# A change to a kernel

A Trainium2 kernel in Tile for eight cores. Each change is traced through the code before it is run; then its result is given, and at the end why.

## The inputs

From the reference program:

~~~python
D_MODEL = 1024
BATCH = 1
SEQ = 512
DEPTH = 2
GRID_W = 64
CTX_LEN = 256
CONV_WIDTH = 512
CONV_TAPS = 3
HG_WIDTH = 512
HG_HEADS = 4
HG_HEAD_DIM = HG_WIDTH // HG_HEADS
MIX_WIDTH = CONV_WIDTH + HG_WIDTH
PROJ_WIDTH = 3 * CONV_WIDTH + 5 * HG_WIDTH
PROJ_SPLITS = (CONV_WIDTH, 2 * CONV_WIDTH, 3 * CONV_WIDTH, 3 * CONV_WIDTH + HG_WIDTH, 3 * CONV_WIDTH + 2 * HG_WIDTH, 3 * CONV_WIDTH + 3 * HG_WIDTH, 3 * CONV_WIDTH + 4 * HG_WIDTH)
CTX_STATE_LO = 3 * CONV_WIDTH + HG_WIDTH
CTX_STATE_HI = 3 * CONV_WIDTH + 4 * HG_WIDTH
CHUNK = 16
N_GROUPS = 4
EXPERTS_PER_GROUP = 8
N_EXPERTS = N_GROUPS * EXPERTS_PER_GROUP
TOP_K = 2
D_EXPERT = 512
ROUTE_BLOCK = 128
N_MOD = 6
NORM_EPS = 1e-6
kernel_name = 'hybrid_conv_hgrn2_hmoe_dit'
_first_inputs = setup_float32
_narrow_inputs = setup_float32
~~~

The reference program's inputs, by name, type and shape, before any split over the cores:

~~~text
x: bfloat16 [1, 512, 1024]
c: bfloat16 [1, 1024]
ctx: bfloat16 [1, 256, 1024]
c_ctx: bfloat16 [1024]
norm_w: bfloat16 [2, 2, 1024]
w_ada: bfloat16 [2, 1024, 6144]
b_ada: bfloat16 [2, 6144]
w_in: bfloat16 [2, 1024, 4096]
conv_w: bfloat16 [2, 3, 512]
conv_norm_w: bfloat16 [2, 512]
hg_lb: bfloat16 [2, 2, 512]
hg_norm_w: bfloat16 [2, 128]
w_out: bfloat16 [2, 1024, 1024]
w_rg: bfloat16 [2, 1024, 4]
b_rg: bfloat16 [2, 4]
w_re: bfloat16 [2, 1024, 32]
b_re: bfloat16 [2, 32]
w_e_gu: bfloat16 [2, 32, 1024, 1024]
w_e_down: bfloat16 [2, 32, 512, 1024]
final_norm_w: bfloat16 [1024]
~~~

## The kernel

This version passes the check below. Parts that the changes do not touch are left out, as marked.

~~~python
import numpy as np
import ml_dtypes
import concourse.bass as bass
from concourse import mybir
F32 = mybir.dt.float32
BF = mybir.dt.bfloat16
U32 = mybir.dt.uint32
I32 = mybir.dt.int32
ACT = mybir.ActivationFunctionType
ALU = mybir.AluOpType
AX = mybir.AxisListType
DBG = None
NC = 8
GROUP = [list(range(NC))]
EPS = 1e-6
LOG_FLOOR = 2e-9
LEVELS = (64, 32, 16, 8)
NSET = 6
def input_shard_spec():
    A = ("core_a", "core_b", "hbm")
    return {
        "x": (None, A, None),
        "ctx": (None, A, None),
        "w_ada": (None, None, A),
        "b_ada": (None, A),
        "conv_w": (None, None, A),
        "hg_lb": (None, None, A),
        "w_e_gu": (None, A, None, None),
        "w_e_down": (None, A, None, None),
    }
def _const_tables():
# ... lines 32 to 34 left out
    W = np.zeros((n, 2, NSET, n), np.float32)
    for si, H in enumerate(LEVELS):
        m = (t // (2 * H)) * 2 * H + H
        up = t >= m
# ... lines 39 to 50 left out
    su = (tau < t).astype(np.float32)
    iota = np.broadcast_to(np.arange(n, dtype=np.float32)[None], (n, n))
    s = np.arange(n)[:, None]
    tt = (s // 32) * 32 + np.arange(32)[None, :]
# ... lines 55 to 65 left out
C_W = 0
C_WO = C_W + 2 * NSET * 128
C_SU = C_WO + 256
C_IOTA = C_SU + 128
C_MASK = C_IOTA + 128
C_ONES = C_MASK + 96
C_M128 = C_ONES + 128
C_CM = C_M128 + 128
C_END = C_CM + 128
R_FN = 0
R_HG = 8
R_CN = 10
R_LB = 18
R_CV = 20
R_C, R_CC, R_BA, R_NW = 0, 8, 16, 28
def kernel(tc, ins, outs):
# ... lines 82 to 84 left out
    V, S, G, T = nc.vector, nc.scalar, nc.gpsimd, nc.tensor
    def dbg(name, ap):
        if DBG is None:
            return
        sh = list(ap.shape)
        d = nc.dram_tensor("dbg_" + name, sh, ap.dtype)
        DBG.append("dbg_" + name)
        nc.sync.dma_start(out=d.ap() if hasattr(d, "ap") and callable(getattr(d, "ap")) else d[tuple(slice(None) for _ in sh)], in_=ap)
    from contextlib import ExitStack
    with ExitStack() as es:
        ET = mybir.EngineType
# ... lines 96 to 100 left out
        class _Cur:
            def tile(self, *a, **k):
                return self.cur.tile(*a, **k)
# ... lines 104 to 108 left out
        def ps(shape, dt=F32, name="ps"):
            return pp.tile(shape, dt, name=name, tag="ps")
        vca = ipool.tile([60, 128], BF, name="vca")
        vec = cpool.tile([32, 128], BF, name="vec")
        ca = cpool.tile([128, 256], BF, name="ca")
        cb = cpool.tile([128, C_END], BF, name="cb")
        xin = ipool.tile([96, 1024], BF, name="xin")
# ... lines 116 to 118 left out
        wada0 = ipool.tile([128, 8, 768], BF, name="wada0")
# ... lines 120 to 131 left out
        hv01 = cpool.tile([64, 2], F32, name="hv01")
        ident = ca[:, 0:128]
        ones = cb[:, C_ONES:C_ONES + 128]
        def load_win(l, gate=None):
            w = wpool.tile([128, 8, 640], BF, name="win", tag="win")
            if gate is not None:
                gate(w[:, 0, 128:129])
            src = ins["w_in"][l].rearrange("(kt p) c -> p kt c", p=128)
            for dst, sec in ((128, 4), (192, 5)):
                nc.sync.dma_start(out=w[:, :, dst:dst + 64], in_=src[:, :, bass.ds(pid * 64 + sec * 512, 64)])
            nc.sync.dma_start(out=w[:, :, 256:384], in_=src[:, :, bass.ds((pid // 2) * 128 + 6 * 512, 128)])
            def rest(secs, gate=None):
                if gate is not None:
                    gate(w[:, 0, 0:1])
                for dst, sec in secs:
                    nc.sync.dma_start(out=w[:, :, dst:dst + 64], in_=src[:, :, bass.ds(pid * 64 + sec * 512, 64)])
            return w, rest
        W_Q, W_C = ((0, 3), (64, 3)), ((384, 0), (448, 7), (512, 1), (576, 2))
        def load_wout(l, gate=None):
            wr = wpool.tile([128, 4, 1024], BF, name="wor", tag="wor")
            wc = wpool.tile([128, 4, 1024], BF, name="woc", tag="woc")
# ... lines 153 to 156 left out
            wr36 = wpool.tile([128, 8, 36], BF, name="wr36", tag="wr36")
            nc.sync.dma_start(out=wr36[:, :, 0:4], in_=ins["w_rg"][l].rearrange("(kt p) c -> p kt c", p=128))
            nc.sync.dma_start(out=wr36[:, :, 4:36], in_=ins["w_re"][l].rearrange("(kt p) c -> p kt c", p=128))
            wrf = wpool.tile([128, 8, 36], F32, name="wrf", tag="wrf")
            brf = wpool.tile([128, 36], BF, name="brf", tag="brf")
            nc.sync.dma_start(out=brf[:, 0:4], in_=ins["b_rg"][l:l + 1, :].broadcast_to([128, 4]))
            nc.sync.dma_start(out=brf[:, 4:36], in_=ins["b_re"][l:l + 1, :].broadcast_to([128, 32]))
            return wr, wc, wrf, brf, wr36
        def load_expert(l, e, p, gate=None, later=None):
            gu = p.tile([128, 8, 1024], BF, name="gu", tag="gu", bufs=3 if p is epool else 1)
            dn = p.tile([128, 4, 1024], BF, name="dn", tag="dn", bufs=3 if p is epool else 1)
# ... lines 168 to 171 left out
            def rest():
                nc.sync.dma_start(out=dn[:], in_=ins["w_e_down"][l, e].rearrange("(kt p) c -> p kt c", p=128))
# ... lines 174 to 180 left out
        def late_loads():
            nc.sync.dma_start(out=hv01[:], in_=hdram[bass.ds(pid, 1), :].broadcast_to([64, 2]))
            nc.sync.dma_start(out=vec[R_FN:R_FN + 8, :], in_=ins["final_norm_w"].rearrange("(a p) -> a p", p=128))
            nc.sync.dma_start(out=vec[R_HG:R_HG + 2, :], in_=ins["hg_norm_w"][:, :])
            nc.sync.dma_start(out=vec[R_CN:R_CN + 8, :], in_=ins["conv_norm_w"].rearrange("l (r p) -> (l r) p", p=128))
            nc.sync.dma_start(out=vec[R_LB:R_LB + 2, :].rearrange("l (d c) -> l d c", d=2), in_=ins["hg_lb"].rearrange("d l c -> l d c"))
            nc.sync.dma_start(out=vec[R_CV:R_CV + 6, 0:64], in_=ins["conv_w"].rearrange("l t c -> (l t) c"))
        vap = ps([128, 60], BF)
        T.transpose(vap[:], vca[:], ca[0:60, 0:60])
        vat = cpool.tile([128, 60], F32, name="vat")
        V.tensor_copy(vat[:], vap[:])
        sc = cpool.tile([128, 8, 2], BF, name="sc")
        S.activation(sc[:], vat[:, R_C:R_C + 16].rearrange("p (v k) -> p k v", v=2), ACT.Silu)
        def ada(l, w):
            mine = cpool.tile([128, 12], F32, name="mine", tag="mine", bufs=2)
            p_ = ps([128, 6, 2])
            for j in range(6):
                for kt in range(8):
                    T.matmul(p_[:, j, :], lhsT=w[:, kt, j * 128:j * 128 + 128], rhs=sc[:, kt, :], start=(kt == 0), stop=(kt == 7))
            V.tensor_tensor(mine[:].rearrange("p (j v) -> p j v", v=2), p_[:], vat[:, R_BA + 6 * l:R_BA + 6 * l + 6].unsqueeze(2).broadcast_to([128, 6, 2]), op=ALU.add)
            return mine
        allm = [cpool.tile([128, 8, 12], F32, name="allm", tag="allm%d" % l) for l in range(2)]
        xT = cpool.tile([128, 8, 96], F32, name="xT")
# ... lines 204 to 207 left out
        epst = cpool.tile([128, 1], F32, name="epst")
# ... lines 209 to 215 left out
        def expand(l):
            al = allm[l][:].rearrange("p r (j v) -> p (r j) v", v=2)
            mods = {m: al[:, 8 * m:8 * m + 8, :] for m in (2, 5)}
            for i, (ms, mc) in enumerate(((0, 1), (3, 4))):
                a1 = cpool.tile([128, 8, 2], F32, name="a1", tag="a1_%d" % i, bufs=2)
                nw = vat[:, R_NW + 16 * l + 8 * i:R_NW + 16 * l + 8 * i + 8].unsqueeze(2).broadcast_to([128, 8, 2])
                V.scalar_tensor_tensor(a1[:], al[:, 8 * mc:8 * mc + 8, :], 1.0, nw, op0=ALU.add, op1=ALU.mult)
                mods["A%d" % i] = a1[:]
                mods["B%d" % i] = al[:, 8 * ms:8 * ms + 8, :]
            return mods
        def halves(nt):
            return [(0, 0, 64)] + ([(1, 64, 96)] if nt == 96 else [])
        def mtt(dst, src, mod, nt, op, k0=0, k1=8):
            for v, c0, c1 in halves(nt):
                V.tensor_tensor(dst[:, :, c0:c1], src[:, :, c0:c1], mod[:, k0:k1, v:v + 1].broadcast_to([128, k1 - k0, c1 - c0]), op=op)
        def rstd_of(ssps, dst):
            lnv = pool.tile(list(dst.shape), F32, name="lnv", tag="lnv%d" % dst.shape[-1])
            S.activation(lnv[:], ssps, ACT.Ln, bias=epst[0:dst.shape[0], :])
            S.activation(dst, lnv[:], ACT.Exp, scale=-0.5)
        def norm_stats(nt):
            S.preload_act_table_set("natural_log_exp_and_others")
            sq = pool.tile([128, 8, nt], BF, name="sq", tag="sq")
            S.activation(sq[:], xT[:, :, 0:nt], ACT.Square)
            p_ = ps([128, nt])
            for dt in range(8):
                T.matmul(p_[:], lhsT=ca[:, 128:256], rhs=sq[:, dt, :], start=(dt == 0), stop=(dt == 7))
            r = pool.tile([128, nt], F32, name="rstd", tag="rstd%d" % nt)
            rstd_of(p_[:], r[:])
            return r
        def normmod(mods, i, nt, dst, dstb):
            xn = pool.tile([128, 8, nt], F32, name="xn", tag="xn")
            r = norm_stats(nt)
            mtt(xn[:], xT[:, :, 0:nt], mods["A%d" % i], nt, ALU.mult)
            if i == 0:
                S.preload_act_table_set("silu_and_others")
            V.tensor_tensor(xn[:], xn[:], r[:].unsqueeze(1).broadcast_to([128, 8, nt]), op=ALU.mult)
            if dst is not None:
                mtt(dst, xn[:], mods["B%d" % i], nt, ALU.add)
                S.copy(dstb, dst)
            else:
                mtt(dstb, xn[:], mods["B%d" % i], nt, ALU.add)
        def mixer(l, every, early, mid):
            last = l == 1
            w = win[l]
            ntk = 64 if last else 96
            groups = ("lat",) if last else ("lat", "ctx")
            send = pool.tile([128, 8, 2, ntk], BF, name="send", tag="send")
            def tok_rhs(g, kt):
                return every[0][:, kt] if g == "lat" else every[1][:, kt]
            def tile_lhs(ti, kt):
                if ti < 4:
                    return every[0][:, kt, 2 * ti:2 * ti + 2, :]
                return every[1][:, kt, 4 * (ti - 4):4 * (ti - 4) + 4, :]
            lgf = pool.tile([128, 6, 128], BF, name="lgf", tag="lgf")
            kt_ = pool.tile([128, 6, 128], BF, name="ktok", tag="ktok")
            vt_ = pool.tile([128, 6, 128], BF, name="vtok", tag="vtok")
            th = pool.tile([128, 6, 128], F32, name="th", tag="th")
            for pr in (2, 0, 1):
                p_ = ps([128, 2, 256])
                for j in range(2):
                    for kt in range(8):
                        T.matmul(p_[:, j, :], lhsT=tile_lhs(2 * pr + j, kt), rhs=w[:, kt, 128:384], start=(kt == 0), stop=(kt == 7))
                thp = th[:, 2 * pr:2 * pr + 2, :]
                S.activation(thp, p_[:, :, 0:128], ACT.Tanh, scale=0.5)
                kd = kt_[:, 2 * pr:2 * pr + 2, :]
                if not last:
                    V.tensor_scalar(kd, thp, -0.5, 0.5, op0=ALU.mult, op1=ALU.add)
                    V.tensor_scalar(thp, thp, 1.0, 2 * LOG_FLOOR, op0=ALU.add, op1=ALU.max)
                else:
                    hl = lbrow[:, 1:2, :].broadcast_to([128, 2, 128])
                    V.scalar_tensor_tensor(kd, thp, 1.0, hl, op0=ALU.subtract, op1=ALU.mult)
                    V.scalar_tensor_tensor(thp, thp, 1.0, hl, op0=ALU.add, op1=ALU.mult)
                    V.tensor_tensor(thp, lbrow[:, 0:1, :].broadcast_to([128, 2, 128]), thp, op=ALU.subtract)
                    V.tensor_scalar(thp, thp, LOG_FLOOR, None, op0=ALU.max)
                V.tensor_copy(vt_[:, 2 * pr:2 * pr + 2, :], p_[:, :, 128:256])
            qc = pool.tile([128, 768], BF, name="qc", tag="qc")
            kc = pool.tile([128, 768], BF, name="kc", tag="kc")
            gpos = {"lat": (0, 512), "ctx": (512, 256)}
            tiles = (0, 1, 2, 3) if last else (0, 1, 2, 3, 4, 5)
            nkc = 128 * len(tiles)
            for g in groups:
                o, n = gpos[g]
                p_ = ps([128, n])
                for kt in range(8):
                    T.matmul(p_[:], lhsT=w[:, kt, 0:128], rhs=tok_rhs(g, kt), start=(kt == 0), stop=(kt == 7))
                sq = pool.tile([128, n], F32, name="sigq", tag="sigq")
                S.activation(sq[:], p_[:], ACT.Tanh, scale=0.5)
                V.scalar_tensor_tensor(qc[:, o:o + n], sq[:], 1.0, p_[:], op0=ALU.add, op1=ALU.mult)
            pk = ps([128, 6, 128], BF)
            for ti in tiles:
                T.transpose(pk[:, ti, :], kt_[:, ti, :], ident)
            V.tensor_copy(kc[:, 0:nkc], pk[:, 0:len(tiles), :].rearrange("p t c -> p (t c)"))
            S.preload_act_table_set("natural_log_exp_and_others")
            S.activation(lgf[:], th[:], ACT.Ln, scale=1.0 if last else 0.5)
            p1t, p2t, pct, sct, Pt = {}, {}, {}, {}, {}
            def gate_mm(g):
                o, n = gpos[g]
                p1 = ps([128, n])
                for kt in range(8):
                    T.matmul(p1[:], lhsT=w[:, kt, 384:512], rhs=tok_rhs(g, kt), start=(kt == 0), stop=(kt == 7))
                p1s = pool.tile([128, n], F32, name="p1s", tag="p1s" + g)
                V.tensor_copy(p1s[:], p1[:])
                p1t[g] = p1s
            def gate_act(g):
                o, n = gpos[g]
                c0, c1 = (0, 64) if g == "lat" else (64, 96)
                p1 = p1t[g]
                sg = pool.tile([128, n], F32, name="sigg", tag="sigq")
                S.activation(sg[64:128, :], p1[64:128, :], ACT.Tanh, scale=0.5)
                V.scalar_tensor_tensor(send[64:128, :, 0, c0:c1], sg[64:128, :].rearrange("p (r t) -> p r t", r=8), 1.0, p1[64:128, :].rearrange("p (r t) -> p r t", r=8), op0=ALU.add, op1=ALU.mult)
            def conv_mm(g):
                o, n = gpos[g]
                p2 = ps([128, n])
                for kt in range(8):
                    T.matmul(p2[:], lhsT=w[:, kt, 512:640], rhs=tok_rhs(g, kt), start=(kt == 0), stop=(kt == 7))
                p2t[g] = p2
            def conv_u(g):
                o, n = gpos[g]
                p2 = p2t[g]
                hvs = pool.tile([64, n], F32, name="hvs", tag="sigq")
                V.tensor_copy(hvs[:], p2[64:128, :])
                if g == "lat":
                    V.tensor_tensor(upl[:, 1:9, 1:65], p2[0:64, :].rearrange("p (r t) -> p r t", r=8), hvs[:].rearrange("p (r t) -> p r t", r=8), op=ALU.mult)
                else:
                    V.tensor_tensor(upc[:, 1:257], p2[0:64, :], hvs[:], op=ALU.mult)
            def taps(g):
                o, n = gpos[g]
                pc = ps([64, n])
                if g == "lat":
                    tp = [(upl[:, 1:9, 1:65], 4), (upl[:, 1:9, 0:64], 0), (upl[:, 1:9, 2:66], 1), (upl[:, 0:8, 1:65], 2), (upl[:, 2:10, 1:65], 3)]
                else:
                    tp = [(upc[:, 1:257], 4), (upc[:, 0:256], 5), (upc[:, 2:258], 6)]
                for i, (ap, di) in enumerate(tp):
                    T.matmul(pc[:], lhsT=dgs[l][:, di, :], rhs=ap, start=(i == 0), stop=(i == len(tp) - 1))
                pct[g] = pc
            def conv_out(g):
                o, n = gpos[g]
                c0, c1 = (0, 64) if g == "lat" else (64, 96)
                pc = pct[g]
                V.tensor_tensor(send[0:64, :, 0, c0:c1], pc[:].rearrange("p (r t) -> p r t", r=8), p1t[g][0:64, :].rearrange("p (r t) -> p r t", r=8), op=ALU.mult)
            if last:
                gate_mm("lat")
            mid()
            big = pool.tile([128, 6144], BF, name="big", tag="big")
            E = big[:, 0:3072].rearrange("p (s t c) -> p s t c", t=6, s=4)
            ED = big[:, 3072:4608].rearrange("p (a t c) -> p a t c", a=2, t=6)
            EN = big[:, 4608:5376].rearrange("p (t c) -> p t c", t=6)
            KO = big[:, 5376:6144].rearrange("p (t c) -> p t c", t=6)
            for ti in (tiles if last else (4, 5, 0, 1, 2, 3)):
                pl = ps([128, 512])
                pd = ps([128, 256])
                for d in range(2):
                    lh = lgf[:, ti, d * 64:d * 64 + 64]
                    base = C_W + d * NSET * 128
                    T.matmul(pl[d * 64:d * 64 + 64, :], lhsT=lh, rhs=cb[:, base:base + 512], start=True, stop=True)
                    T.matmul(pd[d * 64:d * 64 + 64, :], lhsT=lh, rhs=cb[:, base + 512:base + 768], start=True, stop=True)
                S.activation(E[:, :, ti, :], pl[:].rearrange("p (s c) -> p s c", s=4), ACT.Exp)
                S.activation(ED[:, :, ti, :], pd[:].rearrange("p (a c) -> p a c", a=2), ACT.Exp)
                S.activation(EN[:, ti, :], pd[:, 0:128], ACT.Exp, scale=-1.0)
            early()
            QD = pool.tile([128, 768], BF, name="QD", tag="QD")
            KD = pool.tile([128, 768], BF, name="KD", tag="KD")
            QI = pool.tile([128, 768], BF, name="QI", tag="QI")
            def products(g, X):
                o, n = gpos[g]
                t0, nt = o // 128, n // 128
                q3 = qc[:, o:o + n].rearrange("p (t c) -> p t c", c=128)
                k3 = kc[:, o:o + n].rearrange("p (t c) -> p t c", c=128)
                for si, H in enumerate(LEVELS):
                    def half(ap, par):
                        return ap.rearrange("p t (b two h) -> p (t b) two h", two=2, h=H)[:, :, par, :]
                    for d, rows in ((0, slice(0, 64)), (1, slice(64, 128))):
                        for (dst, src, par) in ((QL, q3, 1 - d), (KL, k3, d)):
                            X.tensor_tensor(half(dst[rows, si, t0:t0 + nt, :], par), half(src[rows], par), half(E[rows, si, t0:t0 + nt, :], par), op=ALU.mult)
                X.tensor_tensor(QD[:, o:o + n], qc[:, o:o + n], ED[:, 0, t0:t0 + nt, :].rearrange("p t c -> p (t c)"), op=ALU.mult)
                X.tensor_tensor(KD[:, o:o + n], kc[:, o:o + n], EN[:, t0:t0 + nt, :].rearrange("p t c -> p (t c)"), op=ALU.mult)
                X.tensor_tensor(QI[:, o:o + n], qc[:, o:o + n], ED[:, 1, t0:t0 + nt, :].rearrange("p t c -> p (t c)"), op=ALU.mult)
            if not last:
                products("ctx", G)
            forder = [4, 5, 0, 1, 2, 3]
            border = [5, 4, 3, 2, 1, 0]
            pt = ps([128, 6])
            for i in range(6):
                T.matmul(pt[0:64, i:i + 1], lhsT=lgf[:, forder[i], 0:64], rhs=ones[:, 0:1], start=True, stop=True)
                T.matmul(pt[64:128, i:i + 1], lhsT=lgf[:, border[i], 64:128], rhs=ones[:, 0:1], start=True, stop=True)
            dch = pool.tile([128, 6], F32, name="dch", tag="dch")
            S.activation(dch[:], pt[:], ACT.Exp)
            eo = pool.tile([128, 6, 128], BF, name="eo", tag="eo")
            for d in range(2):
                p_ = ps([128, 6, 64])
                T.matmul(p_[:], lhsT=cb[:, C_WO + d * 128:C_WO + d * 128 + 128], rhs=lgf[:, :, d * 64:d * 64 + 64], start=True, stop=True)
                S.activation(eo[:, :, d * 64:d * 64 + 64], p_[:], ACT.Exp)
            S.preload_act_table_set("silu_and_others")
            for g in groups:
                if not (last and g == "lat"):
                    gate_mm(g)
            for g in groups:
                conv_mm(g)
            products("lat", V)
            V.tensor_tensor(KO, eo[:], kt_[:], op=ALU.mult)
            for g in groups:
                conv_u(g)
            for g in groups:
                gate_act(g)
            def states():
                if not last:
                    G.memset(Sb[0:64, 4, :], 0.0)
                    G.memset(Sb[64:128, 5, :], 0.0)
                stp = None
                p_ = ps([128, 512])
                pn = ps([128, 128])
                pv = [p_[:, 128 * i:128 * i + 128] for i in range(4)] + [pn[:]]
                for i in range(5):
                    T.matmul(pv[i][0:64, :], lhsT=KO[:, forder[i], 0:64], rhs=vt_[:, forder[i], :], start=True, stop=True)
                    T.matmul(pv[i][64:128, :], lhsT=KO[:, border[i], 64:128], rhs=vt_[:, border[i], :], start=True, stop=True)
                for i in range(5):
                    st = pool.tile([128, 128], F32, name="st", tag="st", bufs=3)
                    if stp is None:
                        V.tensor_copy(st[:], pv[i])
                    else:
                        V.scalar_tensor_tensor(st[:], stp[:], dch[:, i:i + 1], pv[i], op0=ALU.mult, op1=ALU.add)
                    if forder[i + 1] in tiles:
                        G.tensor_copy(Sb[0:64, forder[i + 1], :], st[0:64, :])
                    if border[i + 1] in tiles:
                        G.tensor_copy(Sb[64:128, border[i + 1], :], st[64:128, :])
                    stp = st
            def scores(g):
                o, n = gpos[g]
                t0, nt = o // 128, n // 128
                poff = ps([128, n])
                pf, pb, p8 = ps([128, nt, 32]), ps([128, nt, 32]), ps([128, nt, 32])
                for j in range(nt):
                    ti = t0 + j
                    c = j * 128
                    T.matmul(poff[:, c:c + 128], lhsT=KL[:, 0, ti, :], rhs=QL[:, 0, ti, :], start=True, stop=False, skip_group_check=True)
                    for b in range(2):
                        sl = slice(64 * b, 64 * b + 64)
                        T.matmul(poff[sl, c + 64 * b:c + 64 * b + 64], lhsT=KL[:, 1, ti, sl], rhs=QL[:, 1, ti, sl], start=False, stop=False, skip_group_check=True)
                    for b in range(4):
                        sl = slice(32 * b, 32 * b + 32)
                        T.matmul(poff[sl, c + 32 * b:c + 32 * b + 32], lhsT=KL[:, 2, ti, sl], rhs=QL[:, 2, ti, sl], start=False, stop=(b == 3), skip_group_check=True)
                    for b in range(4):
                        sl = slice(32 * b, 32 * b + 32)
                        T.matmul(p8[sl, j, :], lhsT=KL[:, 3, ti, sl], rhs=QL[:, 3, ti, sl], start=True, stop=True)
                    for b in range(4):
                        sl = slice(32 * b, 32 * b + 32)
                        cs = slice(o + c + 32 * b, o + c + 32 * b + 32)
                        T.matmul(pf[sl, j, :], lhsT=KD[0:64, cs], rhs=QD[0:64, cs], start=True, stop=True)
                        T.matmul(pb[sl, j, :], lhsT=KD[64:128, cs], rhs=QD[64:128, cs], start=True, stop=True)
                sct[g] = (poff, pf, pb, p8)
            def weights(g):
                o, n = gpos[g]
                nt = n // 128
                poff, pf, pb, p8 = sct[g]
                P = pool.tile([128, nt, 128], BF, name="P", tag="P" + g)
                po3 = poff[:].rearrange("p (t c) -> p t c", c=128)
                S.activation(P[:], po3, ACT.Copy)
                c3 = pool.tile([128, 3, nt, 32], F32, name="c3", tag="c3")
                c1 = pool.tile([128, nt, 32], F32, name="c1", tag="c1")
                for mi, src in enumerate((pf, pb, p8)):
                    m_ = cb[:, C_MASK + 32 * mi:C_MASK + 32 * mi + 32].unsqueeze(1).broadcast_to([128, nt, 32])
                    V.tensor_tensor(c3[:, mi], src[:], m_, op=ALU.mult)
                V.tensor_tensor(c1[:], c3[:, 0], c3[:, 1], op=ALU.add)
                V.tensor_tensor(c1[:], c1[:], c3[:, 2], op=ALU.add)
                for b in range(4):
                    sl = slice(32 * b, 32 * b + 32)
                    V.tensor_tensor(P[sl, :, sl], po3[sl, :, sl], c1[sl], op=ALU.add)
                Pt[g] = P
            def outs_(g):
                o, n = gpos[g]
                t0, nt = o // 128, n // 128
                P = Pt[g]
                po = ps([128, n])
                for j in range(nt):
                    ti = t0 + j
                    T.matmul(po[:, j * 128:j * 128 + 128], lhsT=vt_[:, ti, :], rhs=P[:, j, :], start=True, stop=False)
                    T.matmul(po[:, j * 128:j * 128 + 128], lhsT=Sb[:, ti, :], rhs=QI[:, ti * 128:ti * 128 + 128], start=False, stop=True)
                c0, c1_ = (0, 64) if g == "lat" else (64, 96)
                S.activation(send[:, :, 1, c0:c1_], po[:].rearrange("p (r t) -> p r t", r=8), ACT.Copy, scale=0.5)
            Sb = pool.tile([128, 6, 128], BF, name="Sb", tag="Sb")
            if last:
                scores("lat")
                states()
                taps("lat")
                weights("lat")
                conv_out("lat")
                outs_("lat")
            else:
                scores("ctx")
                scores("lat")
                weights("ctx")
                states()
                taps("lat")
                taps("ctx")
                weights("lat")
                outs_("ctx")
                conv_out("lat")
                conv_out("ctx")
                outs_("lat")
            return send
        def combine(l, rx, wo, mods, nt):
            wr, wc, wrf, brf, wr36 = wo
            V.tensor_copy(wrf[:], wr36[:])
            o = pool.tile([128, 4, nt], F32, name="osum", tag="osum")
            rv = rx[:].rearrange("p (h two) a t -> p h two a t", two=2)
            V.tensor_tensor(o[:], rv[:, :, 0, 1, 0:nt], rv[:, :, 1, 1, 0:nt], op=ALU.add)
            sqo = pool.tile([128, 4, nt], BF, name="sqo", tag="sqo")
            S.activation(sqo[:], o[:], ACT.Square)
            sqc = pool.tile([128, 8, nt], BF, name="sqc", tag="sqc")
            S.activation(sqc[0:64], rx[0:64, :, 0, 0:nt], ACT.Square)
            p_ = ps([128, 4, nt])
            T.matmul(p_[:], lhsT=cb[:, C_M128:C_M128 + 128], rhs=sqo[:], start=True, stop=True)
            p2 = ps([64, nt])
            for r in range(8):
                T.matmul(p2[:], lhsT=cb[0:64, C_CM:C_CM + 64], rhs=sqc[0:64, r, :], start=(r == 0), stop=(r == 7))
            rso = pool.tile([128, 4, nt], F32, name="rso", tag="rso")
            rsc = pool.tile([64, nt], F32, name="rsc", tag="rsc")
            rstd_of(p_[:], rso[:])
            rstd_of(p2[:], rsc[:])
            yr = pool.tile([128, 4, nt], BF, name="yr", tag="yr")
            yc = pool.tile([128, 4, nt], BF, name="yc", tag="yc")
            V.tensor_tensor(o[:], o[:], rso[:], op=ALU.mult)
            V.scalar_tensor_tensor(yr[0:64], o[0:64], vt[0:64, R_HG + l:R_HG + l + 1], rv[64:128, :, 0, 0, 0:nt], op0=ALU.mult, op1=ALU.mult)
            V.scalar_tensor_tensor(yr[64:128], o[64:128], vt[64:128, R_HG + l:R_HG + l + 1], rv[64:128, :, 1, 0, 0:nt], op0=ALU.mult, op1=ALU.mult)
            for b in range(2):
                V.tensor_tensor(yc[64 * b:64 * b + 64], rv[0:64, :, b, 0, 0:nt], rsc[:].unsqueeze(1).broadcast_to([64, 4, nt]), op=ALU.mult)
            for hf in range(2):
                p_ = ps([128, 4, 128])
# ... lines 544 to 549 left out
                tm = pool.tile([128, 4, nt], F32, name="tm", tag="tm", bufs=2)
                mtt(tm[:], p_[:, :, 0:nt], mods[2], nt, ALU.mult, hf * 4, hf * 4 + 4)
                V.tensor_tensor(xT[:, hf * 4:hf * 4 + 4, 0:nt], xT[:, hf * 4:hf * 4 + 4, 0:nt], tm[:], op=ALU.add)
        iota32 = cpool.tile([128, 32], F32, name="iota32")
        Lg = cpool.tile([128, 8], F32, name="Lg")
        V.memset(Lg[:], -3e38)
        def route(l, h2f, wo, nt, hs):
# ... lines 557 to 560 left out
            Le = pool.tile([nt, 32], F32, name="Le", tag="Le")
            V.tensor_tensor(Lg[0:nt, 0:4], p_[:, 0:4], brf[0:nt, 0:4], op=ALU.add)
            V.tensor_tensor(Le[:], p_[:, 4:36], brf[0:nt, 4:36], op=ALU.add)
            g8 = pool.tile([nt, 8], F32, name="g8", tag="g8")
            gi = pool.tile([nt, 8], U32, name="gi", tag="gi")
            V.max(g8[:], Lg[0:nt, :])
            V.max_index(gi[:], g8[:], Lg[0:nt, :])
            sm = pool.tile([nt, 16], F32, name="sm", tag="sm")
            V.tensor_copy(sm[:, 0:1], gi[:, 0:1])
            V.tensor_scalar(sm[:, 1:2], g8[:, 0:1], -1.0, None, op0=ALU.mult)
            eg = pool.tile([nt, 4], F32, name="eg", tag="eg")
            S.activation(eg[:], Lg[0:nt, 0:4], ACT.Exp, bias=sm[:, 1:2], accum_out=sm[:, 2:3])
            V.reciprocal(sm[:, 3:4], sm[:, 2:3])
            oh = pool.tile([nt, 4], F32, name="oh", tag="oh")
            V.tensor_scalar(oh[:], iota32[0:nt, 0:4], sm[:, 0:1], -1e30, op0=ALU.not_equal, op1=ALU.mult)
            Lm = pool.tile([nt, 4, 8], F32, name="Lm", tag="Lm")
            V.tensor_tensor(Lm[:], Le[:].rearrange("p (g e) -> p g e", g=4), oh[:].unsqueeze(2).broadcast_to([nt, 4, 8]), op=ALU.add)
            m8 = pool.tile([nt, 8], F32, name="m8", tag="m8")
            mi = pool.tile([nt, 8], U32, name="mi", tag="mi")
            lm = Lm[:].rearrange("p g e -> p (g e)")
            V.max(m8[:], lm)
            V.max_index(mi[:], m8[:], lm)
            V.tensor_copy(sm[:, 4:6], mi[:, 0:2])
            V.tensor_scalar(sm[:, 6:7], m8[:, 0:1], -1.0, None, op0=ALU.mult)
            S.activation(sm[:, 7:8], m8[:, 1:2], ACT.Exp, bias=sm[:, 6:7])
# ... lines 586 to 589 left out
            ga = pool.tile([nt, 32], F32, name="ga", tag="ga")
            gb = pool.tile([nt, 32], F32, name="gb", tag="gb")
# ... lines 592 to 594 left out
        iotap = cpool.tile([128, 1], F32, name="iotap")
        io32 = cb[:, C_IOTA:C_IOTA + 128]
        NS = 3
        def plan(l, gall, nt, mp):
            mg = pool.tile([nt, 8, 4], F32, name="mg", tag="mg")
            V.tensor_copy(mg[:], gall[:, :, bass.ds(pid * 4, 4)])
            sel = pool.tile([nt, 8, 4], BF, name="sel", tag="sel")
            V.tensor_scalar(sel[:], mg[:], 0.0, None, op0=ALU.not_equal)
            pz = ps([nt, 8, 4])
            T.matmul(pz[:], lhsT=cb[0:nt, C_SU:C_SU + nt], rhs=sel[:], start=True, stop=False, skip_group_check=True)
            for r in range(7):
                T.matmul(pz[:, r + 1:8, :], lhsT=ones[0:nt, 0:nt], rhs=sel[:, r:r + 1, :].broadcast_to([nt, 7 - r, 4]), start=False, stop=(r == 6), skip_group_check=True)
            pcn = ps([128, 4])
            for r in range(8):
                T.matmul(pcn[:], lhsT=ones[0:nt, 0:128], rhs=sel[:, r, :], start=(r == 0), stop=(r == 7))
            ci = pool.tile([128, 4], I32, name="ci", tag="ci")
            V.tensor_scalar(ci[:], pcn[:], 127.0, None, op0=ALU.add)
            V.tensor_scalar(ci[:], ci[:], 7, None, op0=ALU.arith_shift_right)
            xe = pool.tile([128, 4], F32, name="xe", tag="xe")
            V.tensor_scalar(xe[:], ci[:], -1.0, 0.0, op0=ALU.add, op1=ALU.max)
            bend = pool.tile([128, 5], F32, name="bend", tag="bend")
# ... lines 616 to 618 left out
            pos = pool.tile([nt, 8, 4], F32, name="pos", tag="pos")
            V.tensor_copy(pos[:], pz[:])
            pd = pool.tile([nt, 8, 4], I32, name="pd", tag="pd")
            V.tensor_copy(pd[:], pz[:])
            V.tensor_scalar(pd[:], pd[:], 7, None, op0=ALU.arith_shift_right)
            pdf = pool.tile([nt, 8, 4], F32, name="pdf", tag="pdf")
# ... lines 625 to 627 left out
            V.tensor_scalar(pos[:], pos[:], -1.0, None, op0=ALU.add)
            e4 = io32[0:nt, 0:4].unsqueeze(1).broadcast_to([nt, 8, 4])
            spill = pool.tile([nt, 8, 4], F32, name="spill", tag="spill")
            V.tensor_scalar(spill[:], pdf[:], 0.0, None, op0=ALU.is_gt)
            off = pool.tile([nt, 4], F32, name="off", tag="off")
            V.tensor_tensor(off[:], bend[0:nt, 0:4], io32[0:nt, 0:4], op=ALU.subtract)
            V.tensor_scalar(off[:], off[:], 3.0, None, op0=ALU.add)
            blk = pool.tile([nt, 8, 4], F32, name="blk", tag="blk")
            V.tensor_tensor(blk[:], pdf[:], off[:].unsqueeze(1).broadcast_to([nt, 8, 4]), op=ALU.add)
            V.tensor_tensor(blk[:], blk[:], spill[:], op=ALU.mult)
            V.tensor_tensor(blk[:], blk[:], e4, op=ALU.add)
            B = pool.tile([nt, 8, 4, 128], BF, name="Boh", tag="Boh")
            posb = pool.tile([nt, 32], BF, name="posb", tag="posb")
            V.tensor_copy(posb[:], pos[:].rearrange("p r e -> p (r e)"))
            Bv = B[:].rearrange("p r e c -> p (r e) c")
            for h in range(4):
                V.tensor_tensor(Bv[:, 8 * h:8 * h + 8, :], io32[0:nt].unsqueeze(1).broadcast_to([nt, 8, 128]), posb[:, 8 * h:8 * h + 8].unsqueeze(2).broadcast_to([nt, 8, 128]), op=ALU.is_equal)
            A = pool.tile([nt, 32, 4, 16], BF, name="Aoh", tag="Aoh")
            V.tensor_tensor(A[:, :, 3, :], io32[0:nt, 0:16].unsqueeze(1).broadcast_to([nt, 32, 16]), blk[:].rearrange("p r e -> p (r e)").unsqueeze(2).broadcast_to([nt, 32, 16]), op=ALU.is_equal)
            S.activation(A[:, :, 0, :], A[:, :, 3, :], ACT.Copy, scale=iotap[0:nt])
            V.tensor_tensor(A[:, :, 2, :], A[:, :, 3, :], mg[:].rearrange("p r e -> p (r e)").unsqueeze(2).broadcast_to([nt, 32, 16]), op=ALU.mult)
            V.tensor_tensor(A[:, :, 1, :], A[:, :, 3, :], rofc[l][0:nt].unsqueeze(2).broadcast_to([nt, 32, 16]), op=ALU.mult)
            pt = ps([128, 64])
            for i in range(32):
                T.matmul(pt[:], lhsT=B[:, i // 4, i % 4, :], rhs=A[:, i].rearrange("p a b -> p (a b)"), start=(i == 0), stop=(i == 31))
            em = pool.tile([128, 3, 16], F32, name="em", tag="em")
            for e in range(3):
                V.tensor_scalar(em[:, e, :], io32[:, 0:16], bend[:, e + 1:e + 2], None, op0=ALU.is_ge)
            ireg = mp.tile([128, 32], I32, name="ireg", tag="ireg")
            bf = pool.tile([128, 16], F32, name="bf", tag="bf")
# ... lines 658 to 666 left out
            nm = pool.tile([128, 4], F32, name="nm", tag="nm")
# ... lines 668 to 672 left out
            tf = mp.tile([128, 4, 16], F32, name="tf", tag="tf")
            V.tensor_copy(tf[:], pt[:].rearrange("p (a b) -> p a b", b=16))
            tk = pool.tile([128, 16], F32, name="tk", tag="tk")
            V.tensor_tensor(tk[:], tf[:, 0, :], tf[:, 1, :], op=ALU.add)
            tok = mp.tile([128, 16], U32, name="tok", tag="tok")
            V.tensor_copy(tok[:], tk[:])
            dum = pool.tile([128, 1], F32, name="dum", tag="dum")
            V.tensor_scalar(dum[:], iotap[:], float(8 * nt), None, op0=ALU.add)
            un = pool.tile([128, 16], F32, name="un", tag="un")
            V.tensor_scalar(un[:], tf[:, 3, :], 0.0, dum[:], op0=ALU.is_equal, op1=ALU.mult)
            sidx = mp.tile([128, 16], U32, name="sidx", tag="sidx")
            V.tensor_tensor(sidx[:], un[:], tk[:], op=ALU.add)
            return tok, sidx, tf[:, 2, :], ireg
        def gather(h2d, tokc):
            xr = pool.tile([128, 1024], BF, name="xr", tag="rows", bufs=5)
            G.indirect_dma_start(out=xr[:], out_offset=None, in_=h2d[:, :], in_offset=bass.IndirectOffsetOnAxis(ap=tokc, axis=0))
            p_ = ps([128, 8, 128], BF)
            for k in range(8):
                T.transpose(p_[:, k, :], xr[:, k * 128:k * 128 + 128], ident)
            return p_
        def scatter(part, sidc, Y):
            G.indirect_dma_start(out=part[:, :], out_offset=bass.IndirectOffsetOnAxis(ap=sidc, axis=0), in_=Y[:], in_offset=None, compute_op=ALU.add)
        def block(l, h2d, part, tokc, sidc, gate, gu, dn):
            p_ = gather(h2d, tokc)
            xs = pool.tile([128, 8, 128], BF, name="yb", tag="rows", bufs=5)
            V.tensor_copy(xs[:], p_[:])
            pa = ps([128, 512])
            pu = ps([128, 512])
            for h, pp_ in enumerate((pa, pu)):
                for kt in range(8):
                    T.matmul(pp_[:], lhsT=xs[:, kt, :], rhs=gu[:, kt, 512 * h:512 * h + 512], start=(kt == 0), stop=(kt == 7))
            ht = pool.tile([128, 4, 512], BF, name="hT", tag="hT")
# ... lines 705 to 711 left out
            Y = pool.tile([128, 1024], BF, name="Y", tag="rows", bufs=5)
# ... lines 713 to 718 left out
        def moe(l, h2d, part, tabs, nt, ex, done, mp, gathered):
# ... lines 720 to 726 left out
            def dyn(eng, e, ap):
                return ap.shape_from_register(eng.shape_register(e))
            xs = pool.tile([128, 4, 8, 512], BF, name="xs", tag="xs")
            sa = [pool.tile([128, 512], BF, name="sa", tag="sa%d" % i) for i in range(2)]
            su = [pool.tile([128, 512], BF, name="su", tag="su%d" % i) for i in range(2)]
# ... lines 732 to 740 left out
            def scat(j, src):
                p_ = ps([128, 8, 128], BF)
                for k in range(8):
                    T.transpose(p_[:, k, :], src[:, k, :], ident)
                Y = pool.tile([128, 1024], BF, name="Y", tag="rows", bufs=5)
                pf_ = p_[:].rearrange("p k c -> p (k c)")
                S.activation(Y[:, 0:512], pf_[:, 0:512], ACT.Copy, scale=gate[:, j:j + 1])
                V.tensor_scalar(Y[:, 512:1024], pf_[:, 512:1024], gate[:, j:j + 1], None, op0=ALU.mult)
                scatter(part, sidx[:, j:j + 1], Y)
            def up(e):
                gu, dn = ex[e]
                hT = pool.tile([128, 4, 512], BF, name="hT", tag="hT")
                for ft in range(4):
                    pa, pu = ps([128, 512]), ps([128, 512])
                    for h, pp_ in enumerate((pa, pu)):
                        for kt in range(8):
                            T.matmul(dyn(T, e, pp_[:]), lhsT=gu[:, kt, 512 * h + ft * 128:512 * h + ft * 128 + 128], rhs=dyn(T, e, xs[:, e, kt, :]), start=(kt == 0), stop=(kt == 7))
# ... lines 758 to 762 left out
            def down(e, hT):
                gu, dn = ex[e]
                for dt in range(8):
                    py = ps([128, 512])
                    for ft in range(4):
                        T.matmul(dyn(T, e, py[:]), lhsT=dn[:, ft, dt * 128:dt * 128 + 128], rhs=dyn(T, e, hT[:, ft, :]), start=(ft == 0), stop=(ft == 3))
                    if dt % 2:
                        S.activation(dyn(S, e, xs[:, e, dt, :]), dyn(S, e, py[:]), ACT.Copy)
                    else:
                        V.tensor_copy(dyn(V, e, xs[:, e, dt, :]), dyn(V, e, py[:]))
                done(e)
# ... lines 774 to 778 left out
            for j in range(4, 4 + NS):
                yb = pool.tile([128, 8, 128], BF, name="yb", tag="rows", bufs=5)
# ... lines 781 to 783 left out
            with tc.For_i(0, nx) as i:
                ev = nc.values_load(ireg[0:1, bass.ds(i + 16 + NS, 1)], engines=(ET.SP,), min_val=0, max_val=3)
                gu = mp.tile([128, 8, 1024], BF, name="gu", tag="gu")
                dn = mp.tile([128, 4, 1024], BF, name="dn", tag="dn")
# ... lines 788 to 790 left out
                t1 = pool.tile([128, 1], U32, name="t1", tag="t1")
                s1 = pool.tile([128, 1], U32, name="s1", tag="s1")
                g1 = pool.tile([128, 1], F32, name="g1", tag="g1")
# ... lines 794 to 797 left out
        QL = cpool.tile([128, 4, 6, 128], BF, name="QL")
        KL = cpool.tile([128, 4, 6, 128], BF, name="KL")
        G.memset(QL[:], 0.0)
        G.memset(KL[:], 0.0)
        upl = cpool.tile([64, 10, 66], BF, name="upl")
        upc = cpool.tile([64, 258], BF, name="upc")
        G.memset(upl[:], 0.0)
        G.memset(upc[:], 0.0)
        vt = cpool.tile([128, 32], F32, name="vt")
        rofc = [cpool.tile([128, 32], BF, name="rofc", tag="rofc%d" % l) for l in range(2)]
        zt0 = cpool.tile([128, 1024], BF, name="zt")
        lbv = cpool.tile([128, 3], F32, name="lbv")
        lbrow = cpool.tile([128, 2, 128], F32, name="lbrow")
        dgs, later = [], []
        def after(dep):
            n = dep.shape[0]
            return lambda ap: V.tensor_copy(ap[0:n], dep)
        for l in range(2):
# ... lines 816 to 818 left out
            with tc.sbuf_pool(name="mix%d" % l, bufs=1) as pool.cur:
                hb = pool.tile([128, 8, 96], BF, name="hb", tag="hb")
                normmod(mods, 0, 96, None, hb[:])
                evl = pool.tile([128, 8, 8, 64], BF, name="evl", tag="evl")
                evc = pool.tile([128, 8, 8, 32], BF, name="evc", tag="evc")
# ... lines 824 to 829 left out
                def setup_lb():
                    lbd = pool.tile([128, 1], F32, name="lbd", tag="lbd")
                    V.tensor_tensor(lbd[:], vt[:, R_LB + 1:R_LB + 2], vt[:, R_LB:R_LB + 1], op=ALU.subtract)
                    lbt = pool.tile([128, 1], F32, name="lbt", tag="lbt")
# ... lines 834 to 837 left out
                    onesf = pool.tile([128, 128], F32, name="onesf", tag="onesf")
                    V.memset(onesf[:], 1.0)
                    for j in range(2):
                        dg = pool.tile([128, 128], F32, name="dg", tag="dg")
# ... lines 842 to 845 left out
                def setup():
                    V.tensor_copy(iota32[:], cb[:, C_IOTA:C_IOTA + 32])
                    for l_, n_ in ((0, 96), (1, 64)):
                        V.tensor_scalar(rofc[l_][:].rearrange("p (r e) -> p r e", e=4), iota32[:, 0:8].unsqueeze(2).broadcast_to([128, 8, 4]), float(n_), None, op0=ALU.mult)
                    ipt = ps([128, 1])
                    T.matmul(ipt[:], lhsT=cb[:, C_SU:C_SU + 128], rhs=ones[:, 0:1], start=True, stop=True)
                    V.tensor_copy(iotap[:], ipt[:])
                    vps = ps([128, 32], BF)
# ... lines 854 to 856 left out
                    def conv_diags(l):
                        cw = cpool.tile([64, 7], F32, name="cw", tag="cw%d" % l)
# ... lines 859 to 868 left out
                        dgs = cpool.tile([64, 7, 64], BF, name="dgs", tag="dgs%d" % l)
# ... lines 870 to 873 left out
                if l == 0:
                    win0_rest(W_Q, after(evc[:, 0, 0, 0:1]))
                    nc.sync.dma_start(out=cb[:], in_=cdram[:, :])
                    late_loads()
                    wada1 = pool.tile([128, 6144], BF, name="wada1", tag="big")
# ... lines 879 to 891 left out
                dbg("evc%d" % l, evc[:])
                def early():
                    if l == 0:
                        setup()
                def mid():
                    if l == 0:
                        mine.append(ada(1, wada1))
                mine = []
                tc.no_sync_barrier()
                with tc.manual_schedule(engines={ET.PE, ET.DVE}):
                    send = mixer(l, every, early, mid)
                tc.no_sync_barrier()
                if l == 0:
# ... lines 905 to 912 left out
                if l == 0:
                    mine1 = mine[0]
                    h2d, part = [], []
                    for l_, n_ in ((0, 96), (1, 64)):
                        h2d.append(nc.dram_tensor("h2d%d" % l_, [8 * n_, 1024], BF))
                        part.append(nc.dram_tensor("part%d" % l_, [8 * n_ + 128, 1024], BF))
                rx = pool.tile([128, 8, 2, nt], BF, name="rx", tag="rx")
# ... lines 920 to 926 left out
                def zero(l_, n_):
                    nc.sync.dma_start(out=part[l_][:, :].rearrange("(a p) f -> p a f", p=128), in_=zt0[:].unsqueeze(1).broadcast_to([128, (8 * n_ + 128) // 128, 1024]))
                if l == 0:
                    ex.append(load_expert(l, 2, epool, gate=after(rx[:, 0, 0, 0:1])))
# ... lines 931 to 937 left out
            with tc.sbuf_pool(name="rt%d" % l, bufs=1) as pool.cur:
                wo_ = wo
                h2f = pool.tile([128, 8, nt], F32, name="h2f", tag="h2f")
                h2b = pool.tile([128, 8, nt], BF, name="h2b", tag="h2b")
                normmod(mods, 1, nt, h2f[:], h2b[:])
                hs = pool.tile([nt, 1024], BF, name="hs", tag="hs")
# ... lines 944 to 947 left out
                gm = pool.tile([nt, 32], BF, name="gm", tag="gm")
                gall = pool.tile([nt, 8, 32], BF, name="gall", tag="gall")
# ... lines 950 to 962 left out
            with tc.sbuf_pool(name="blk%d" % l, bufs=1) as pool.cur:
                def gathered(dep):
                    if l == 0:
                        nwo.append(load_wout(1, gate=after(dep)))
                        win[1], r_ = load_win(1)
                        r_(W_Q + W_C)
                        zero(1, 64)
                def done(e):
                    pass
# ... lines 972 to 979 left out
                rf = mp.tile([128, 8, 1024], BF, name="rf", tag="gu")[0:nt]
# ... lines 981 to 986 left out
                for hf in range(2):
# ... lines 988 to 992 left out
                    tm = pool.tile([128, 4, nt], F32, name="tm", tag="tm", bufs=2)
# ... lines 994 to 1000 left out
        xn = pool.tile([128, 8, 64], F32, name="xn", tag="xn")
        V.tensor_tensor(xn[:], xT[:, :, 0:64], r[:].unsqueeze(1).broadcast_to([128, 8, 64]), op=ALU.mult)
        yb = pool.tile([128, 8, 64], BF, name="yb", tag="yb")
        V.tensor_tensor(yb[:], xn[:], vt[:, R_FN:R_FN + 8].unsqueeze(2).broadcast_to([128, 8, 64]), op=ALU.mult)
        p_ = ps([64, 8, 128], BF)
        for dt in range(8):
            T.transpose(p_[:, dt, :], yb[:, dt, :], ident)
        ys = pool.tile([64, 1024], BF, name="ys", tag="ys")
        S.copy(ys[:], p_[:].rearrange("p k c -> p (k c)"))
        ya = pool.tile([64, 2, 8, 512], BF, name="ya", tag="ya")
# ... lines 1011 to 1018 left out
~~~

## The check

Each version is built for the chip and then run in the instruction-level simulator with its race detector on. The run must end, and the outputs must be finite and agree with the reference within bounds. A version can fail by a data race, a semaphore race, a deadlock, NaN or inf, wrong values, a read of memory that it has not written, or a refusal by the build. The simulator fills memory that was never written with NaN and refuses most reads of bytes that still belong to an earlier tile. Tile gives a tile its slot at its first write; tiles of one tag take their slots in the order in which the code first writes them, while other ready work may be reordered; a deadlock over slots is found when the kernel is built. The race detector takes semaphore waits and drains, with what follows from them, as order. Queue order serves between TensorE's matmuls and transposes, except in the row-tile case below; on another engine it does not order a compute instruction's write after an earlier compute instruction's read, whatever the distance. It also counts as data races, when nothing orders them, two engines on one PSUM bank and 32-partition quadrant, reads included; two matmuls from different row tiles of one tiling mode into one bank and quadrant; and two Pool instructions in which different Q7 cores both read or both write the same 16 partitions, the cores being counted from each operand's start partition. A wait on an engine's compute instruction covers its earlier compute instructions. Most reads of SBUF or PSUM bytes last written under another tensor's name are refused, padding included.

## Change 1, to the kernel above

~~~diff
--- before.py
+++ after.py
@@ -305,6 +305,7 @@
             for ti in tiles:
                 T.transpose(pk[:, ti, :], kt_[:, ti, :], ident)
             V.tensor_copy(kc[:, 0:nkc], pk[:, 0:len(tiles), :].rearrange("p t c -> p (t c)"))
+            early()
             S.preload_act_table_set("natural_log_exp_and_others")
             S.activation(lgf[:], th[:], ACT.Ln, scale=1.0 if last else 0.5)
             p1t, p2t, pct, sct, Pt = {}, {}, {}, {}, {}
@@ -372,7 +373,6 @@
                 S.activation(E[:, :, ti, :], pl[:].rearrange("p (s c) -> p s c", s=4), ACT.Exp)
                 S.activation(ED[:, :, ti, :], pd[:].rearrange("p (a c) -> p a c", a=2), ACT.Exp)
                 S.activation(EN[:, ti, :], pd[:, 0:128], ACT.Exp, scale=-1.0)
-            early()
             QD = pool.tile([128, 768], BF, name="QD", tag="QD")
             KD = pool.tile([128, 768], BF, name="KD", tag="KD")
             QI = pool.tile([128, 768], BF, name="QI", tag="QI")
@@ -443,7 +443,8 @@
                 o, n = gpos[g]
                 t0, nt = o // 128, n // 128
                 poff = ps([128, n])
-                pf, pb, p8 = ps([128, nt, 32]), ps([128, nt, 32]), ps([128, nt, 32])
+                pd3 = ps([128, 3, nt, 32])
+                pf, pb, p8 = pd3[:, 0], pd3[:, 1], pd3[:, 2]
                 for j in range(nt):
                     ti = t0 + j
                     c = j * 128
@@ -462,19 +463,18 @@
                         cs = slice(o + c + 32 * b, o + c + 32 * b + 32)
                         T.matmul(pf[sl, j, :], lhsT=KD[0:64, cs], rhs=QD[0:64, cs], start=True, stop=True)
                         T.matmul(pb[sl, j, :], lhsT=KD[64:128, cs], rhs=QD[64:128, cs], start=True, stop=True)
-                sct[g] = (poff, pf, pb, p8)
+                sct[g] = (poff, pd3)
             def weights(g):
                 o, n = gpos[g]
                 nt = n // 128
-                poff, pf, pb, p8 = sct[g]
+                poff, pd3 = sct[g]
                 P = pool.tile([128, nt, 128], BF, name="P", tag="P" + g)
                 po3 = poff[:].rearrange("p (t c) -> p t c", c=128)
                 S.activation(P[:], po3, ACT.Copy)
                 c3 = pool.tile([128, 3, nt, 32], F32, name="c3", tag="c3")
                 c1 = pool.tile([128, nt, 32], F32, name="c1", tag="c1")
-                for mi, src in enumerate((pf, pb, p8)):
-                    m_ = cb[:, C_MASK + 32 * mi:C_MASK + 32 * mi + 32].unsqueeze(1).broadcast_to([128, nt, 32])
-                    V.tensor_tensor(c3[:, mi], src[:], m_, op=ALU.mult)
+                m_ = cb[:, C_MASK:C_MASK + 96].rearrange("p (m c) -> p m c", m=3).unsqueeze(2).broadcast_to([128, 3, nt, 32])
+                V.tensor_tensor(c3[:], pd3[:], m_, op=ALU.mult)
                 V.tensor_tensor(c1[:], c3[:, 0], c3[:, 1], op=ALU.add)
                 V.tensor_tensor(c1[:], c1[:], c3[:, 2], op=ALU.add)
                 for b in range(4):
~~~

### Trace

1. The diff, hunk by hunk.
 - Hunk 1 adds `early()` after the `kc` copy, before the Ln table preload. At `l == 0` this runs `setup()`, which uses `ps` tiles, `iota32`, `rofc`, `iotap`, `vt` and `dgs`.
 - Hunk 2 removes `early()` after the E/ED/EN loop.
 - Hunk 3 replaces three `ps` tiles `pf`, `pb`, `p8` with one `pd3` of `[128, 3, nt, 32]` F32, tag "ps", and makes the three names views of it.
 - Hunk 4 stores `(poff, pd3)` in `sct`, and merges three mask multiplies into one `V.tensor_tensor` over `[128, 3, nt, 32]`.

2. Does the moved `early()` read anything not yet written? `setup` reads `cb` and, in its left-out lines, probably the vectors of `late_loads`. `nc.sync.dma_start(out=cb[:], in_=cdram[:, :])` and `late_loads()` are both written before `mixer` is called, so the new position is still after both writes. The printed outputs `iota32`, `rofc` and `iotap` have no reader between the two call sites. Part of `setup` is left out (lines 854 to 856, 859 to 868 and 870 to 873), so its remaining lines cannot be checked.

3. Could the move block a slot? At the new site `pk` has just been read by the `V.tensor_copy(kc...)`. In the old order the `ps` tiles of `mid()` and of the loop came before setup's; now setup's come first. Printed, `ipt` is written by one matmul and read by `V.tensor_copy(iotap[:], ipt[:])` in the same place in program order. That consumer needs nothing from the loop that was crossed, so no cycle shows in the printed lines.

4. Does `pd3` fit one bank? For "lat", nt = 4: 3*4*32 = 384 fp32 = 1536 bytes. For "ctx", nt = 2: 192 fp32 = 768 bytes. Both are below 2048, so every view lies in one bank: for "lat", `pf` at bytes 0 to 511, `pb` at 512 to 1023, `p8` at 1024 to 1535.

5. Does `start=True` on one view spoil another? Each matmul into `pd3` is a complete group (`start=True, stop=True`). A later `first_mm` clears bits over the bank and quadrant but leaves data, and nothing accumulates afterwards. The values therefore survive on this account.

6. Which array tiles do the matmuls use? For j = 0, b = 0, with `sl` = 0:32:
 - `T.matmul(p8[sl, j, :], lhsT=KL[:, 3, ti, sl], ...)` contracts over 128 partitions, all rows.
 - `T.matmul(pf[sl, j, :], lhsT=KD[0:64, cs], rhs=QD[0:64, cs], ...)` contracts over partitions 0 to 63: row tile 0, 64 rows, column tile 0.
 - `T.matmul(pb[sl, j, :], lhsT=KD[64:128, cs], rhs=QD[64:128, cs], ...)` contracts over partitions 64 to 127: row tile 64, 64 rows, column tile 0.
 The last two have the same tile size, 64 rows by 32 columns, hence one tiling mode with different row tiles. Both write partitions 0 to 31 of the output.

7. Is anything ordering the `pf` write before the `pb` write? Before the change they went to separate `ps` tiles, so to separate banks. Now both write bank(`pd3`), quadrant 0, in adjacent instructions. The Trainium skill's PSUM page says that different row tiles cannot access one PSUM bank at the same time, that software must synchronise them, and that two such writes into one bank and quadrant raise the collision error. Tile gives a TensorE pair only queue order, and the check states that this does not serve across row tiles. No wait lies between the two lines; they are neighbours on one queue.

8. Does it recur? At b = 1, 2, 3 the same pair hits quadrants 1, 2, 3. From `pb` at b to `pf` at b+1 the quadrant differs, so that pair is clear. At a middle trip, j = 2 of "lat", the intervening poff and `p8` matmuls are full-row, but the `pf`/`pb` pair of each b stays adjacent. At the last, j = 3, b = 3, `pf` and `pb` meet in quadrant 3. It first occurs in layer 0 in `scores("ctx")`, at j = 0, b = 0.

9. The merged multiply: `m_` is columns C_MASK to C_MASK+95 viewed `(m c)` with a zero step over nt, so mask mi takes columns 32*mi onward, as before. It has one PSUM input, one SBUF input and an SBUF output `c3`; shapes agree at `[128, 3, nt, 32]`. VectorE reads a bank that TensorE wrote, and the dependency on tile `pd3` covers that read. This closes.

10. Weighing. The move of `early()` and the merged mask multiply show no fault in printed lines. The `pf`/`pb` pair, from row tiles 0 and 64 into one bank and quadrant with no wait, is present on every schedule and is met in layer 0's first `scores` call. The forecast is a data race reported between those two matmuls.

Verdict before the run: it fails with a data race (chance of passing: 4 in 100).

### Result

The version failed with a data race.

~~~text
concourse.bass_interp.WorkerRaceCondition: Worker process crashed during simulation: 1 (exit code 1), 2 (exit code 1), 3 (exit code 1), 4 (exit code 1), 5 (exit code 1), 6 (exit code 1), 7 (exit code 1), 8 (exit code 1)
Worker 1 raised bass_rust.PsumBankConflict: PSUM bank conflict (core 0): PE WRITE(ps_689) and the earlier PE WRITE(ps_689) both use PSUM bank 2, partitions 0-31, and nothing orders them: the earlier instruction is PE instruction #534 and engine PE is only synchronized with PE instructions through #442. PSUM collision: two Tensor Engine matmuls from different row tiles (stationary operands at SBUF partitions 0 and 64, tiling mode 64x32) write the same PSUM bank quadrant (partitions 0-31 and 0-31) without ordering. The PE array runs different row tiles of one tiling mode concurrently; on trn2 th [cut]
Prior Instruction I-701 :  PE Matmult out=[dt.float32@ps_689_set:[[192, 32], [1, 32]]] in=[dt.bfloat16@QD_570_set+512:[[768, 64], [1, 32]], dt.bfloat16@KD_571_set+512:[[768, 64], [1, 32]]] start_tensor_calc=True stop_tensor_calc=True tile_size=(64, 32) tile_position=(0, 0) ldweights=False  layer=timed_kernel
Current Instruction I-702 :  PE Matmult out=[dt.float32@ps_689_set+64:[[192, 32], [1, 32]]] in=[dt.bfloat16@QD_570_set+49664:[[768, 64], [1, 32]], dt.bfloat16@KD_571_set+49664:[[768, 64], [1, 32]]] start_tensor_calc=True stop_tensor_calc=True tile_size=(64, 32) tile_position=(64, 0) ldweights=False  layer=timed_kernel
Prior Instruction Traceback:
File "kernel.py", line 902, in kernel
send = mixer(l, every, early, mid)
File "kernel.py", line 504, in mixer
scores("ctx")
File "kernel.py", line 464, in scores
T.matmul(pf[sl, j, :], lhsT=KD[0:64, cs], rhs=QD[0:64, cs], start=True, stop=True)
~~~

## Trying a fix

Steps 6 to 8 found it: I-701 is `pf` (row tile 0), I-702 is `pb` (row tile 64), 64 columns on in `ps_689`, bank 2, partitions 0-31. A repair can give `pb` its own bank; `pf` and `p8` both start at row 0 and can share one.

~~~diff
--- before.py
+++ after.py
@@ -444,6 +444,6 @@
                 t0, nt = o // 128, n // 128
                 poff = ps([128, n])
-                pd3 = ps([128, 3, nt, 32])
-                pf, pb, p8 = pd3[:, 0], pd3[:, 1], pd3[:, 2]
+                pd2, pb = ps([128, 2, nt, 32]), ps([128, nt, 32])
+                pf, p8 = pd2[:, 0], pd2[:, 1]
                 for j in range(nt):
                     ti = t0 + j
@@ -464,9 +464,9 @@
                         T.matmul(pf[sl, j, :], lhsT=KD[0:64, cs], rhs=QD[0:64, cs], start=True, stop=True)
                         T.matmul(pb[sl, j, :], lhsT=KD[64:128, cs], rhs=QD[64:128, cs], start=True, stop=True)
-                sct[g] = (poff, pd3)
+                sct[g] = (poff, pd2, pb)
             def weights(g):
                 o, n = gpos[g]
                 nt = n // 128
-                poff, pd3 = sct[g]
+                poff, pd2, pb = sct[g]
                 P = pool.tile([128, nt, 128], BF, name="P", tag="P" + g)
                 po3 = poff[:].rearrange("p (t c) -> p t c", c=128)
@@ -474,6 +474,8 @@
                 c3 = pool.tile([128, 3, nt, 32], F32, name="c3", tag="c3")
                 c1 = pool.tile([128, nt, 32], F32, name="c1", tag="c1")
-                m_ = cb[:, C_MASK:C_MASK + 96].rearrange("p (m c) -> p m c", m=3).unsqueeze(2).broadcast_to([128, 3, nt, 32])
-                V.tensor_tensor(c3[:], pd3[:], m_, op=ALU.mult)
+                m_ = cb[:, C_MASK:C_MASK + 128].rearrange("p (m two c) -> p m two c", two=2, c=32)[:, :, 0, :].unsqueeze(2).broadcast_to([128, 2, nt, 32])
+                V.tensor_tensor(c3[:, 0:2], pd2[:], m_, op=ALU.mult)
+                mb = cb[:, C_MASK + 32:C_MASK + 64].unsqueeze(1).broadcast_to([128, nt, 32])
+                V.tensor_tensor(c3[:, 2], pb[:], mb, op=ALU.mult)
                 V.tensor_tensor(c1[:], c3[:, 0], c3[:, 1], op=ALU.add)
                 V.tensor_tensor(c1[:], c1[:], c3[:, 2], op=ALU.add)
~~~

Row tile 64 now writes only the bank of `pb`. The detector already let `p8` and `pf` meet in one bank before I-702. Each `scores` call holds three banks, against four before the change, so slots should suffice. The strided mask view picks columns 0 to 31 and 64 to 95, masks 0 and 2. The sum adds `p8` before `pb`, a rounding difference only. The left-out lines of the moved `setup` remain the main risk. Chance of passing: 87 in 100.

The patched version passed the check.

The pass confirms that `pb` in its own bank cures the fault, and that `pf` and `p8` may share a bank in the simulator; the patched version was not run on a chip. It adds no wait. It gives up part of the merge: two mask multiplies where the change had one, and three `ps` tiles per `scores` call where it had two. The strided mask view and the new order of the sum passed only together with the split.

## Why change 1 failed

The case turns on one rule, found in the message and on the Trainium skill's PSUM page: different row tiles of one tiling mode may not write one bank and quadrant together, and software must order them. Queue order does not do that.

In the kernel before the change, separate `ps(...)` tiles for `pf` and `pb` kept the two in separate banks.

On a chip the collision would do harm: the page measures error 1004 at four or more fp32 columns, and each write here has 32.

The trace in hindsight. Step 7 decided it: "Both write bank(`pd3`), quadrant 0, in adjacent instructions", resting on the row tiles read off in step 6, at the "ctx" call that step 8 foresaw. The sizes of step 4 hold when recounted.

The patched version keeps the moved `early()` and passes. That closes, for the simulator, the doubts of steps 2 and 3, which rested partly on the left-out lines of `setup`. The three-mask multiply of step 9 was never run to a verdict: the patched version multiplies two masks at once and `pb` separately. No second fault was named.

To carry over. When a change packs several matmul outputs into one PSUM tile, compare the start partitions of their stationary operands: outputs of different row tiles in one tiling mode need separate banks or quadrants, or a wait or an explicit drain between them.
